# A change to a kernel

A Trainium2 kernel in Tile. Each change is traced through the code before it is run; then its result is given, and at the end why.

## The inputs

From the reference program:

~~~python
D_MODEL = 1024
BATCH = 1
SEQ = 512
DEPTH = 2
POOL_WIDTH = D_MODEL // 4
FOURIER_WIDTH = D_MODEL // 4
ATTN_WIDTH = D_MODEL // 2
POOL_WINDOWS = (2, 4, 8, 16)
N_POOL_GROUPS = len(POOL_WINDOWS)
POOL_GROUP_DIM = POOL_WIDTH // N_POOL_GROUPS
N_FOURIER_GROUPS = 4
FOURIER_GROUP_DIM = FOURIER_WIDTH // N_FOURIER_GROUPS
ATTN_HEADS = 4
ATTN_HEAD_DIM = ATTN_WIDTH // (2 * ATTN_HEADS)
ATTN_V_DIM = 2 * ATTN_HEAD_DIM
Q_BLOCK = 128
D_FF = 2816
IN_COLS = POOL_WIDTH + FOURIER_WIDTH + 3 * ATTN_WIDTH
NORM_EPS = 1e-6
kernel_name = "hybrid_pool_fourier_diffattn_macaron_encoder"
_drawn_inputs = setup_inputs
def setup_inputs(seed: int = 0) -> dict:
    key = jax.random.key(seed)
    ks = jax.random.split(key, 24)
    f32 = jnp.float32
    def nrm(k, shape, fan_in):
        return jax.random.normal(k, shape, f32) * (fan_in ** -0.5)
    def gain(k, shape):
        return 1.0 + 0.05 * jax.random.normal(k, shape, f32)
    return {
        "x": jax.random.normal(ks[0], (BATCH, SEQ, D_MODEL), f32),
        "ffn1_norm": gain(ks[1], (DEPTH, D_MODEL)),
        "ffn1_w_gate": nrm(ks[2], (DEPTH, D_MODEL, D_FF), D_MODEL),
        "ffn1_w_up": nrm(ks[3], (DEPTH, D_MODEL, D_FF), D_MODEL),
        "ffn1_w_down": nrm(ks[4], (DEPTH, D_FF, D_MODEL), D_FF),
        "mix_norm": gain(ks[5], (DEPTH, D_MODEL)),
        "w_in": nrm(ks[6], (DEPTH, D_MODEL, IN_COLS), D_MODEL),
        "pool_w": nrm(ks[7], (DEPTH, N_POOL_GROUPS, POOL_GROUP_DIM, POOL_GROUP_DIM), POOL_GROUP_DIM),
        "pool_scale": gain(ks[8], (DEPTH, POOL_WIDTH)),
        "fourier_w": nrm(ks[9], (DEPTH, FOURIER_WIDTH, FOURIER_WIDTH), FOURIER_WIDTH),
        "lam_q1": 0.1 * jax.random.normal(ks[10], (DEPTH, ATTN_HEAD_DIM), f32),
        "lam_k1": 0.1 * jax.random.normal(ks[11], (DEPTH, ATTN_HEAD_DIM), f32),
        "lam_q2": 0.1 * jax.random.normal(ks[12], (DEPTH, ATTN_HEAD_DIM), f32),
        "lam_k2": 0.1 * jax.random.normal(ks[13], (DEPTH, ATTN_HEAD_DIM), f32),
        "attn_head_norm": gain(ks[14], (DEPTH, ATTN_WIDTH)),
        "w_out": nrm(ks[15], (DEPTH, D_MODEL, D_MODEL), D_MODEL),
        "ffn2_norm": gain(ks[16], (DEPTH, D_MODEL)),
        "ffn2_w_gate": nrm(ks[17], (DEPTH, D_MODEL, D_FF), D_MODEL),
        "ffn2_w_up": nrm(ks[18], (DEPTH, D_MODEL, D_FF), D_MODEL),
        "ffn2_w_down": nrm(ks[19], (DEPTH, D_FF, D_MODEL), D_FF),
        "final_norm": gain(ks[20], (D_MODEL,)),
    }
def setup_inputs(seed=0):
    import zlib
    import numpy as np
    out = dict(_drawn_inputs(seed))
    spreads = {}
    factors = {'lam_k1': 2.683}
    for name, (base, spread) in spreads.items():
        noise = np.random.default_rng([zlib.crc32(name.encode()), seed]).standard_normal(out[name].shape)
        drawn = base * np.exp(spread * noise) if base else spread * noise
        out[name] = __import__('jax').numpy.asarray(drawn.astype(out[name].dtype))
    for name, factor in factors.items():
        out[name] = (out[name] * factor).astype(out[name].dtype)
    return out
~~~

## The kernel

This version passes the check below.

~~~python
import math
import numpy as np
import concourse.bass as bass
from concourse import mybir
from concourse.masks import make_identity
F32 = mybir.dt.float32
F32R = mybir.dt.float32r
I32 = mybir.dt.int32
AF = mybir.ActivationFunctionType
ALU = mybir.AluOpType
PSUM = bass.MemoryType.PSUM
ADD, SUB, MUL, MAX = ALU.add, ALU.subtract, ALU.mult, ALU.max
P = 128
D = 1024
S = 512
L = 2
DFF = 2816
NF = DFF // P
KT = D // P
NK = KT // 2
NPAIR = NF // 2
CHUNKS = ((0, 4), (4, 8), (8, 11))
TH = S // 2
AHEAD = 3
RAWS = 5
NH = 4
EPS = 1e-6
POOL_WINDOWS = (2, 4, 8, 16)
SLOPES = [2.0 ** (-8.0 * (h + 1) / NH) for h in range(NH)]
NT = S // 2 + 2
NG = 56
NWARM = 5
ORDER = (
    "P0 N L P1 E1 P2 E0 S01 S11 S13 E2 V0 S03 S00 S10 S12 S22 S02 S21 T0 V1 GD VE TD T1 X0 S23 S20 Y0 P3 "
    "T2 PD X1 E3 Y1 A GH S30 S32 AE0 AE1 F PL0 X2 S31 S33 PL1 FE0 T3 W0a FE1 Y2 FG0 W1a FG1 TB X3 FD1 FD0 "
    "Y3 W0b W1b W2 W3"
).split()
C_FFN1, C_MIX, C_FFN2, C_FIN = 0, 16, 32, 48
C_PS, C_HN, C_IC, NSMALL = 56, 60, 68, 100
ON_VECTOR = set("AE0 AE1 FE0 FE1 M0 M1 M2 M3 P1 P2 R3 S01 S02 S21 S31 S33 V1 W3 X0 X3 Y2 Y3".split())
ON_SCALAR = set("S01 S03 S10 S11 S12 S20 S30 S32 S33".split())
def build(tc, xt, gu, dn, qk, wv, wfa, wo, pw, fw, small, lamv, alibi, dft_c, dft_s, out):
    nc = tc.nc
    V, A, G, T = nc.vector, nc.scalar, nc.gpsimd, nc.tensor
    with (
        tc.tile_pool(name="const", bufs=1) as cp,
        tc.tile_pool(name="stage", bufs=7) as stp,
        tc.tile_pool(name="whi", bufs=4) as whp,
        tc.tile_pool(name="wlo", bufs=4) as wlp,
        tc.tile_pool(name="act", bufs=2) as atp,
        tc.tile_pool(name="gen", bufs=NG) as gp,
        tc.tile_pool(name="col", bufs=1) as colp,
        tc.tile_pool(name="psum", bufs=8, space=PSUM) as pp,
    ):
        cnt = [0]
        def g(dt=F32, w=S, name="g"):
            cnt[0] += 1
            return gp.tile([P, w], dt, tag="g", name=f"{name}_{cnt[0]}")
        def col(w, name, bufs):
            cnt[0] += 1
            return colp.tile([P, w], F32, tag=name, bufs=bufs, name=f"{name}_{cnt[0]}")
        def bank(name):
            cnt[0] += 1
            return pp.tile([P, S], F32, tag="b", name=f"{name}_{cnt[0]}")
        def f(t):
            return t.bitcast(F32)
        def split(src, hi, lo, lo_eng=None):
            A.activation(hi, src, AF.Copy)
            (lo_eng or V).tensor_tensor(lo, src, f(hi), SUB)
        def mm3(o, lh, ll, rh, rl, start, stop):
            T.matmul(o, lh, rh, start=start, stop=False)
            T.matmul(o, lh, rl, start=False, stop=False)
            T.matmul(o, ll, rh, start=False, stop=stop)
        raws, recipes = [], []
        def raw(src, w=1024, plus=None):
            raws.append((src, w, plus))
            return len(raws) - 1
        def operand_of(t, w=1024, eng=V, then=None):
            recipes.append((t, w, eng, then))
        for l in range(L):
            for n in range(2):
                i = 2 * l + n
                if n:
                    src = {f"P{h}": qk[l, h] for h in range(NH)}
                    src |= {"V0": wv[l, 0], "V1": wv[l, 1], "A": wfa[l, 1], "F": wfa[l, 0]}
                    src |= {"W0a": wo[l, 0], "W1a": wo[l, 1], "W2": wo[l, 2], "W3": wo[l, 3]}
                    for x in ORDER:
                        if x in src:
                            for z in range(2):
                                operand_of(raw(src[x][:, z * 1024 : (z + 1) * 1024]), eng=V if x in ON_VECTOR else G)
                for c0, c1 in CHUNKS:
                    for u in range(c0, c1):
                        a11, a21, a22, a12 = [gu[i, u][:, q * 1024 : (q + 1) * 1024] for q in range(4)]
                        t, t11, t12, t22 = raw(a21, plus=a22), raw(a11), raw(a12), raw(a22)
                        operand_of(t, then=a11)
                        operand_of(t11, then=a21)
                        operand_of(t, then=a12)
                        operand_of(t11)
                        operand_of(t12)
                        operand_of(t22)
                        operand_of(t)
                    for m in range(KT):
                        w = 2 * (c1 - c0) * P
                        operand_of(raw(dn[i, m][:, 2 * c0 * P : 2 * c1 * P], w), w)
        tiles, ready = {}, {}
        pos = [0, 0, 0]
        def load(upto):
            while pos[1] < min(len(raws), upto):
                src, w, plus = raws[pos[1]]
                st = stp.tile([P, 1024], F32, tag="st", name=f"st{pos[1]}")
                nc.sync.dma_start(st[:, 0:w], src)
                if plus is not None:
                    G.dma_start(st[:, 0:w], plus, accum_op=ADD)
                tiles[pos[1]] = st
                pos[1] += 1
        def produce(i, parts=1):
            src, w, eng, then = recipes[i]
            load(src + RAWS)
            t = tiles[src]
            hi = whp.tile([P, 1024], F32R, tag="hi", name=f"hi{i}")
            lo = wlp.tile([P, 1024], F32R, tag="lo", name=f"lo{i}")
            q = w // parts
            for j in range(parts):
                s = slice(j * q, (j + 1) * q)
                split(t[:, s], hi[:, s], lo[:, s], eng)
            if then is not None:
                G.dma_start(t[:, 0:w], then, accum_op=ADD)
            ready[i] = hi, lo
        def operand():
            i = pos[0]
            pos[0] += 1
            while pos[2] < min(len(recipes), i + AHEAD + 1):
                produce(pos[2])
                pos[2] += 1
            return ready.pop(i)
        def weights():
            return (*operand(), *operand())
        sm = cp.tile([P, NSMALL], F32, name="sm")
        nc.sync.dma_start(sm, small)
        X = [cp.tile([P, S], F32, name=f"x{k}") for k in range(KT)]
        for k in range(KT):
            nc.sync.dma_start(X[k], xt[k])
            if k % 2:
                load(k // 2 + 1)
        al = cp.tile([P, 896], F32, name="al")
        ident = cp.tile([P, P], F32, name="ident")
        make_identity(nc, ident)
        ones = cp.tile([P, P], F32R, name="ones")
        onef = cp.tile([P, P], F32, name="onef")
        V.memset(onef, 1.0)
        V.tensor_copy(ones, onef)
        warm = g(w=1, name="warm")
        A.activation(warm, onef[:, 0:1], AF.Silu)
        idle0, idle = g(), g(F32R)
        V.memset(idle0, 0.0)
        V.tensor_copy(idle, idle0)
        wb = bank("idle")
        for n in range(NWARM):
            T.matmul(wb, ones, idle, start=n == 0, stop=n == NWARM - 1)
        zf = [cp.tile([P, P], F32, name=f"zf{i}") for i in range(2)]
        for z in zf:
            G.memset(z, 0.0)
        C5 = 1.5 ** 0.2
        D0 = C5 ** (1.0 / 3.0)
        GUESS = 519526879.0 + round(math.log2(D0) * 2.0 ** 23)
        def rsqrt(ss, n, act):
            v = g(name="v")
            if act:
                A.activation(v, ss, AF.Copy, bias=-0.5 * EPS, scale=-0.5 / n)
            else:
                V.tensor_scalar(v, ss, -0.5 / n, -0.5 * EPS, MUL, ADD)
            return rsqrt_of(v, act)
        def rsqrt_of(v, act, w=S):
            y = g(w=w, name="y")
            t = g(w=w, name="t")
            def square():
                if act:
                    A.activation(t, y, AF.Square)
                else:
                    V.tensor_tensor(t, y, y, MUL)
            V.tensor_scalar(y.bitcast(I32), v.bitcast(I32), -0.5, GUESS, MUL, ADD)
            square()
            V.tensor_tensor(t, t, v, MUL)
            V.scalar_tensor_tensor(y, t, 1.5 * D0 * D0, y, ADD, MUL)
            square()
            V.tensor_tensor(t, t, v, MUL)
            V.scalar_tensor_tensor(t, t, 2.5 / C5**3, t, ADD, MUL)
            V.scalar_tensor_tensor(y, t, 1.875 / C5, y, ADD, MUL)
            return y
        def total(hi, lo):
            b = bank("ss")
            T.matmul(b, ones, hi, start=True, stop=False)
            T.matmul(b, ones, lo, start=False, stop=True)
            return b
        class Norm:
            def __init__(self, c):
                self.c, self.h, self.l, self.acc, self.r = c, {}, {}, None, None
            def feed(self, k):
                self.scaled(k)
                self.squared(k)
            def scaled(self, k):
                gain = sm[:, self.c + k : self.c + k + 1]
                self.h[k], self.l[k] = g(F32R, name="xh"), g(F32R, name="xl")
                V.tensor_scalar(self.h[k], X[k], gain, None, MUL)
                V.scalar_tensor_tensor(self.l[k], X[k], gain, f(self.h[k]), MUL, SUB)
            def squared(self, k):
                sq = g(name="sq")
                A.activation(sq, X[k], AF.Square)
                if self.acc is None:
                    self.acc = sq
                else:
                    (V if k == KT - 1 else G).tensor_tensor(self.acc, self.acc, sq, ADD)
            def end(self):
                if self.r is None:
                    hi, lo = g(F32R), g(F32R)
                    split(self.acc, hi, lo)
                    self.r = rsqrt(total(hi, lo), D, False)
        class PairNorm(Norm):
            def __init__(self, c):
                super().__init__(c)
                self.b, self.x = {}, {}
            def scaled(self, k):
                gain = sm[:, self.c + k : self.c + k + 1]
                self.b[k] = g(name="xg")
                A.activation(self.b[k], X[k], AF.Copy, scale=gain)
                if k % 2 == 0:
                    return
                b1, b2 = self.b.pop(k - 1), self.b.pop(k)
                c0, c1 = slice(0, TH), slice(TH, S)
                ta, tb = g(name="ta"), g(name="tb")
                V.tensor_tensor(ta[:, c0], b1[:, c0], b1[:, c1], SUB)
                V.tensor_tensor(ta[:, c1], b1[:, c1], b2[:, c1], SUB)
                V.tensor_tensor(tb[:, c0], ta[:, c1], b1[:, c0], SUB)
                V.tensor_tensor(tb[:, c1], b2[:, c0], tb[:, c0], ADD)
                one = g(F32R, name="xo")
                split(b1[:, c0], one[:, c0], one[:, c1])
                res = {1: (one[:, c0], one[:, c1])}
                for src, js in ((ta, (5, 7)), (tb, (6, 4)), (b2, (2, 3))):
                    hi, lo = g(F32R, name="xh"), g(F32R, name="xl")
                    split(src, hi, lo)
                    for j, c in zip(js, (c0, c1)):
                        res[j] = hi[:, c], lo[:, c]
                self.x[k // 2] = res
        class Final:
            def __init__(self):
                self.acc, self.xg = None, {}
                self.one = g(w=2, name="one")
                V.memset(self.one, 1.0)
            def feed(self, k):
                sq = g(name="sq")
                A.activation(sq, X[k], AF.Square)
                gain = sm[:, C_FIN + k : C_FIN + k + 1]
                self.xg[k] = g(name="xg")
                A.activation(self.xg[k], X[k], AF.Copy, scale=gain)
                if self.acc is None:
                    self.acc = sq
                elif k < KT - 1:
                    G.tensor_tensor(self.acc, self.acc, sq, ADD)
                else:
                    self.last = sq
            def columns(self, sq):
                b = bank("ss")
                for i in range(4):
                    T.matmul(b[:, i : i + 1], sq[:, i * P : (i + 1) * P], self.one[:, 0:1], start=True, stop=True)
                return b[:, 0:4]
            def finish(self):
                v = g(w=4, name="v")
                V.tensor_scalar(v, self.columns(self.acc), -0.5 / D, -0.5 * EPS, MUL, ADD)
                V.scalar_tensor_tensor(v, self.columns(self.last), -0.5 / D, v, MUL, ADD)
                y = rsqrt_of(v, False, 4)
                r = bank("r")
                dg = g(name="dg")
                for i in range(4):
                    s = slice(i * P, (i + 1) * P)
                    V.tensor_scalar(dg[:, s], ident, y[:, i : i + 1], None, MUL)
                    T.matmul(r[:, s], onef, dg[:, s], start=True, stop=True)
                for k in range(KT):
                    t = g(name="out")
                    V.tensor_tensor(t, r, self.xg[k], MUL)
                    (nc.sync if k % 2 else nc.scalar).dma_start(out[k], t)
        def pair(b, w, rh, rl, ks=range(KT), steps=((0, 4), (4, 7), (7, 8))):
            w0h, w0l, w1h, w1l = w
            order = [(k, z) for q in steps for z in range(2) for k in range(*q) if k in ks]
            for k, z in order:
                wh, wl = (w0h, w0l) if k < 4 else (w1h, w1l)
                s = slice((2 * (k % 4) + z) * P, (2 * (k % 4) + z + 1) * P)
                mm3(b[z], wh[:, s], wl[:, s], rh[k], rl[k], k == 0, k == KT - 1)
        def ffn(nm, nxt, first=False):
            for c0, c1 in CHUNKS:
                ah, alo = [], []
                for u in range(c0, c1):
                    qa, qe, qb, qg = bank("qa"), bank("qe"), bank("qb"), bank("qg")
                    def product(q, j, start, stop):
                        wh, wl = operand()
                        for p in range(NK):
                            xh, xl = nm.x[p][j]
                            for z in range(2):
                                s = slice((2 * p + z) * P, (2 * p + z + 1) * P)
                                o = q[:, z * TH : (z + 1) * TH]
                                k = {"skip_group_check": True}
                                T.matmul(o, wh[:, s], xh, start=start and p == 0 and z == 0, stop=False, **k)
                                T.matmul(o, wl[:, s], xh, start=False, stop=False, **k)
                                T.matmul(o, wh[:, s], xl, start=False, stop=stop and p == NK - 1 and z == 1, **k)
                    product(qe, 5, True, True)
                    if first and u == 0:
                        for k in range(KT):
                            nm.squared(k)
                    product(qa, 1, True, True)
                    q1 = g(name="q1")
                    A.activation(q1, qa, AF.Copy)
                    product(qb, 6, True, True)
                    product(qg, 7, True, True)
                    nm.end()
                    r = [nm.r[:, i * TH : (i + 1) * TH].unsqueeze(1).to_broadcast([P, 2, TH]) for i in range(2)]
                    y, v, w22 = g(name="y"), g(name="v"), g(name="w22")
                    V.tensor_tensor(y, qb, q1, ADD)
                    V.tensor_tensor(v, qe, y, ADD)
                    V.tensor_tensor(w22, qg, v, SUB)
                    product(qa, 2, False, True)
                    product(qg, 4, False, True)
                    product(qe, 3, False, True)
                    t = [atp.tile([P, 2, S], F32, tag="t", name=f"t{cnt[0]}_{i}") for i in range(2)]
                    w12, w21 = g(name="w12"), g(name="w21")
                    def halves(x):
                        return x.rearrange("p (z n) -> p z n", z=2)
                    V.tensor_tensor(t[0][:, :, 0:TH], halves(qa), r[0], MUL)
                    V.tensor_tensor(t[1][:, :, TH:S], halves(w22), r[1], MUL)
                    V.tensor_tensor(w21, qg, y, SUB)
                    V.tensor_tensor(t[1][:, :, 0:TH], halves(w21), r[0], MUL)
                    V.tensor_tensor(w12, qe, y, ADD)
                    V.tensor_tensor(t[0][:, :, TH:S], halves(w12), r[1], MUL)
                    new = []
                    for x in t[::-1]:
                        A.activation(x[:, 0], x[:, 0], AF.Silu)
                        V.tensor_tensor(x[:, 0], x[:, 0], x[:, 1], MUL)
                        h, lo = g(F32R, name="ah"), g(F32R, name="al")
                        split(x[:, 0], h, lo)
                        new.insert(0, (h, lo))
                    ah += [x[0] for x in new]
                    alo += [x[1] for x in new]
                n = 2 * (c1 - c0)
                for m in range(KT):
                    wh, wl = operand()
                    b = bank("dn")
                    for j in range(n):
                        s = slice(j * P, (j + 1) * P)
                        mm3(b, wh[:, s], wl[:, s], ah[j], alo[j], j == 0, j == n - 1)
                    V.scalar_tensor_tensor(X[m], b, 0.5, X[m], MUL, ADD)
                    if c1 == NPAIR:
                        nxt.feed(m)
        def mixer(l, nm, nxt):
            lam0 = 0.8 - 0.6 * math.exp(-0.3 * l)
            yh, yl = {}, {}
            Y_POOL, Y_HEAD, Y_FOUR = (0, 1), (2, 3, 4, 7), (5, 6)
            def emit_y(i, src, eng=None):
                yh[i], yl[i] = g(F32R, name="yh"), g(F32R, name="yl")
                split(src, yh[i], yl[i], eng)
            def proj():
                w = weights()
                b = [bank("pp0"), bank("pp1")]
                pair(b, w, nm.h, nm.l)
                return b
            def qk_parts(h, b):
                tq, tk = g(name="tq"), g(name="tk")
                V.scalar_tensor_tensor(tq, b[0], 0.125 / SLOPES[h], nm.r, MUL, MUL)
                V.tensor_tensor(tk, b[1], nm.r, MUL)
                res = []
                for j in range(2):
                    a, o = slice(64 * j, 64 * j + 64), slice(64 - 64 * j, 128 - 64 * j)
                    qs, kh, kl = g(F32R, name="qs"), g(F32R, name="kh"), g(F32R, name="kl")
                    A.activation(qs[a], tq[a], AF.Copy)
                    A.activation(kh[a], tk[a], AF.Copy)
                    V.tensor_tensor(qs[o], tq[a], f(qs)[a], SUB)
                    V.tensor_tensor(kl[a], tk[a], f(kh)[a], SUB)
                    A.activation(kh[o], tk[a], AF.Copy)
                    A.activation(kl[o], f(kl)[a], AF.Copy)
                    res.append((qs, kh, kl))
                return res
            def scores(h, qt, res):
                u = 384 - P * qt
                mx, nb, rs, rc = col(2, "mx", 4), col(2, "nb", 4), col(2, "rs", 4), col(3, "rc", 4)
                sc = []
                for j in range(2):
                    qs, kh, kl = res[j]
                    b = bank(f"S{h}")
                    T.matmul(b, qs[:, qt * P : (qt + 1) * P], kh, start=True, stop=False)
                    T.matmul(b, qs[:, qt * P : (qt + 1) * P], kl, start=False, stop=True)
                    t = g(name="sc")
                    V.tensor_tensor_reduce(
                        out=t, in0=b, in1=al[:, u : u + S], scale=1.0, scalar=-3.0e38,
                        op0=ADD, op1=MAX, accum_out=mx[:, j : j + 1],
                    )
                    (V if f"M{h}" in ON_VECTOR else G).tensor_scalar(nb[:, j : j + 1], mx[:, j : j + 1], -SLOPES[h], None, MUL)
                    A.activation(t, t, AF.Exp, bias=nb[:, j : j + 1], scale=SLOPES[h], accum_out=rs[:, j : j + 1])
                    sc.append(t)
                V.reciprocal(rc[:, 0:2], rs)
                V.tensor_scalar(rc[:, 2:3], rc[:, 1:2], lm["neg"], None, MUL)
                if f"S{h}{qt}" in ON_SCALAR:
                    A.activation(sc[0], sc[0], AF.Copy, scale=rc[:, 0:1])
                elif f"S{h}{qt}" in ON_VECTOR:
                    V.tensor_scalar(sc[0], sc[0], rc[:, 0:1], None, MUL)
                else:
                    G.tensor_scalar(sc[0], sc[0], rc[:, 0:1], 1.0, MUL, MUL)
                V.scalar_tensor_tensor(sc[0], sc[1], rc[:, 2:3], sc[0], MUL, ADD)
                return sc[0]
            def transposed(h, attn):
                th, tl = [], []
                for kt in range(4):
                    b = bank(f"T{h}")
                    for qt in range(4):
                        T.transpose(b[:, qt * P : (qt + 1) * P], attn[qt][:, kt * P : (kt + 1) * P], ident)
                    hi, lo = g(F32R, name="th"), g(F32R, name="tl")
                    split(b, hi, lo)
                    th.append(hi)
                    tl.append(lo)
                return th, tl
            def weighted(h, tr):
                th, tl = tr
                o = bank(f"AV{h}")
                s = slice(h * P, (h + 1) * P)
                for kt in range(4):
                    mm3(o, vh[kt][:, s], vl[kt][:, s], th[kt], tl[kt], kt == 0, kt == 3)
                sq, hi, lo = g(name="osq"), g(F32R, name="osh"), g(F32R, name="osl")
                A.activation(sq, o, AF.Square)
                split(sq, hi, lo, V if f"X{h}" in ON_VECTOR else G)
                return o, hi, lo
            def head_out(h, o, hi, lo):
                r = rsqrt(total(hi, lo), P, f"R{h}" not in ON_VECTOR)
                t = g(name="yo")
                V.scalar_tensor_tensor(t, o, lm["hn"][:, h : h + 1], r, MUL, MUL)
                emit_y(Y_HEAD[h], t, V if f"Y{h}" in ON_VECTOR else G)
            bk, qkp, attn, tr, av = {}, {}, {h: {} for h in range(NH)}, {}, {}
            lm, vh, vl, pm, four = {}, [], [], {}, {}
            def do_lam():
                lv = g(w=256, name="lv")
                nc.scalar.dma_start(lv, lamv[l])
                lp = g(w=64, name="lp")
                le = col(4, "le", 2)
                for j in range(2):
                    V.tensor_tensor(lp, lv[:, j * 128 : j * 128 + 64], lv[:, j * 128 + 64 : j * 128 + 128], MUL)
                    V.tensor_reduce(le[:, j : j + 1], lp, mybir.AxisListType.X, ADD)
                A.activation(le[:, 0:2], le[:, 0:2], AF.Exp)
                V.tensor_tensor(le[:, 2:3], le[:, 1:2], le[:, 0:1], SUB)
                V.tensor_scalar(le[:, 3:4], le[:, 2:3], -lam0, None, ADD)
                lm["neg"] = le[:, 3:4]
                lm["hn"] = col(4, "hn", 2)
                V.tensor_scalar(lm["hn"], sm[:, C_HN + 4 * l : C_HN + 4 * l + 4], 1.0 - lam0, None, MUL)
            def do_values(c):
                if c == 0:
                    bk["v"] = [bank("v") for _ in range(4)]
                w = weights()
                for kk in range(4):
                    wh, wl = w[2 * (kk // 2)], w[2 * (kk // 2) + 1]
                    s = slice((kk % 2) * S, (kk % 2 + 1) * S)
                    k = 4 * c + kk
                    for tt in range(4):
                        ts = slice(tt * P, (tt + 1) * P)
                        mm3(bk["v"][tt], nm.h[k][:, ts], nm.l[k][:, ts], wh[:, s], wl[:, s], k == 0, k == KT - 1)
            def do_values_out():
                rb = bank("rb")
                for i in range(4):
                    T.transpose(rb[:, i * P : (i + 1) * P], nm.r[:, i * P : (i + 1) * P], ident)
                rcol = col(4, "rcol", 2)
                V.tensor_copy(rcol, rb[:, 0:S:P])
                for tt in range(4):
                    hi, lo = g(F32R, name="vh"), g(F32R, name="vl")
                    A.activation(hi, bk["v"][tt], AF.Copy, scale=rcol[:, tt : tt + 1])
                    V.scalar_tensor_tensor(lo, bk["v"][tt], rcol[:, tt : tt + 1], f(hi), MUL, SUB)
                    vh.append(hi)
                    vl.append(lo)
            def do_pool_loads():
                pwt = g(w=256, name="pw")
                nc.scalar.dma_start(pwt, pw[l])
                four["pw"] = g(F32R, w=256), g(F32R, w=256)
                split(pwt, *four["pw"])
            def do_windows(i):
                e_ = V if f"AE{i}" in ON_VECTOR else G
                W = S + 16
                a = g(w=W, name="pad")
                G.memset(a[:, 0:8], 0.0)
                G.memset(a[:, S + 8 : W], 0.0)
                V.tensor_tensor(a[:, 8 : S + 8], bk["A"][i], nm.r, MUL)
                m = g(name="m")
                sums, cur = [], a
                for n in range(2 if i == 0 else 4):
                    lo_, hi_ = ((1, 0), (1, 1), (2, 2), (4, 4))[n]
                    nw = g(w=W, name="win")
                    c0, c1 = ((1, W), (2, W - 1), (4, W - 3), (8, W - 8))[n]
                    e_.tensor_tensor(nw[:, c0:c1], cur[:, c0 - lo_ : c1 - lo_], cur[:, c0 + hi_ : c1 + hi_], ADD)
                    sums.append(nw)
                    cur = nw
                for n, rows in ((-2, slice(0, 64)), (-1, slice(64, 128))):
                    w = sums[n][rows, 8 : S + 8]
                    V.scalar_tensor_tensor(
                        m[rows], w, 1.0 / POOL_WINDOWS[2 * i + 2 + n], a[rows, 8 : S + 8], MUL, SUB)
                    for n, c in enumerate((slice(0, 8), slice(S - 8, S))):
                        ic = sm[rows, C_IC + 16 * i + 8 * n : C_IC + 16 * i + 8 * n + 8]
                        V.tensor_tensor(m[rows, c], w[:, c], ic, MUL)
                for c in (slice(0, 8), slice(S - 8, S)):
                    V.tensor_tensor(m[:, c], m[:, c], a[:, c.start + 8 : c.stop + 8], SUB)
                pm[i] = m
            def do_pool(i):
                pwh, pwl = four["pw"]
                mh, ml = g(F32R), g(F32R)
                split(pm[i], mh, ml)
                o = bank("PL")
                s = slice(i * P, (i + 1) * P)
                mm3(o, pwh[:, s], pwl[:, s], mh, ml, True, True)
                t = g(name="yp")
                c = C_PS + 2 * l + i
                V.tensor_scalar(t, o, sm[:, c : c + 1], None, MUL)
                emit_y(Y_POOL[i], t)
            def do_fold(i):
                ft, e = g(name="ft"), g(name="e")
                V.tensor_tensor(ft, bk["F"][i], nm.r, MUL)
                (V if f"FE{i}" in ON_VECTOR else G).tensor_tensor(e[:, 1:256], ft[:, 1:256], ft[:, 511:256:-1], ADD)
                V.tensor_tensor(e[:, 257:512], ft[:, 1:256], ft[:, 511:256:-1], SUB)
                V.tensor_copy(e[:, 0:1], ft[:, 0:1])
                V.memset(e[:, 256:257], 0.0)
                V.tensor_copy(zf[i][:, 0:1], ft[:, 256:257])
                eh, el = g(F32R, name="eh"), g(F32R, name="el")
                split(e, eh, el)
                zh, zl = g(F32R, w=P, name="zh"), g(F32R, w=P, name="zl")
                split(zf[i], zh, zl)
                four["e", i] = (eh, el)
                four["z", i] = (zh, zl)
            def do_map_loads():
                four["raw"] = g(name="fw"), g(w=256, name="cs")
                nc.scalar.dma_start(four["raw"][0], fw[l])
                nc.scalar.dma_start(four["raw"][1], dft_c)
            def do_channel_maps():
                fwt, cs = four["raw"]
                fwh, fwl, ch, cl = g(F32R), g(F32R), g(F32R, w=256), g(F32R, w=256)
                split(fwt, fwh, fwl)
                split(cs, ch, cl)
                four["gm"] = []
                for z in range(2):
                    b = bank("GH")
                    zs = slice(z * P, (z + 1) * P)
                    for i in range(2):
                        s = slice(i * 256, (i + 1) * 256)
                        mm3(b[:, s], ch[:, zs], cl[:, zs], fwh[:, s], fwl[:, s], True, True)
                    hi, lo = g(F32R), g(F32R)
                    split(b, hi, lo)
                    four["gm"].append((hi, lo))
            def do_table_loads():
                four["rt"] = [g(w=NT, name="tab") for _ in range(5)]
                for j, t in enumerate(four["rt"]):
                    nc.scalar.dma_start(t, dft_s[:, j * NT : (j + 1) * NT])
            def do_tables():
                four["tab"] = []
                for t in four["rt"]:
                    hi, lo = g(F32R, w=NT), g(F32R, w=NT)
                    split(t, hi, lo)
                    four["tab"].append((hi, lo))
            def do_channels(st):
                b = bank("FG")
                for z in range(2):
                    part = []
                    for i in range(2):
                        s = slice(z * 256 + st * P, z * 256 + (st + 1) * P)
                        eh, el = four["e", i]
                        part.append((eh[:, s], el[:, s], z, i))
                    if z and st == 0:
                        part += [(*four["z", i], 0, i) for i in range(2)]
                    for n, (lh, ll, zz, i) in enumerate(part):
                        s = slice(i * 256, (i + 1) * 256)
                        gh, gl = four["gm"][zz]
                        mm3(b[:, z * 256 : (z + 1) * 256], lh, ll, gh[:, s], gl[:, s], n == 0, n == len(part) - 1)
                hi, lo = g(F32R), g(F32R)
                split(b, hi, lo)
                four["fg", st] = (hi, lo)
            def do_positions(ct):
                fg, tabs = [four["fg", 0], four["fg", 1]], four["tab"]
                bp, bq = bank("FP"), bank("FQ")
                for z, b in ((0, bp), (1, bq)):
                    s = slice(z * 256 + ct * P, z * 256 + (ct + 1) * P)
                    for st in range(2):
                        rh, rl = tabs[2 * z + st]
                        mm3(b[:, 0:NT], fg[st][0][:, s], fg[st][1][:, s], rh, rl, st == 0, z == 1 and st == 1)
                s = slice(256 + ct * P, 256 + (ct + 1) * P)
                T.matmul(bp[:, 0:NT], fg[0][0][:, s], tabs[4][0], start=False, stop=False)
                T.matmul(bp[:, 0:NT], fg[0][1][:, s], tabs[4][0], start=False, stop=True)
                pf, t = g(w=NT, name="pf"), g(name="yf")
                A.activation(pf, bp[:, 0:NT], AF.Copy)
                V.tensor_tensor(t[:, 0:257], pf[:, 0:257], bq[:, 0:257], ADD)
                V.tensor_tensor(t[:, 511:256:-1], pf[:, 1:256], bq[:, 1:256], SUB)
                emit_y(Y_FOUR[ct], t)
            def do_out(c, ks=range(KT)):
                if ("w", c) not in bk:
                    bk["w", c] = weights()
                    bk["o", c] = [bank("wo0"), bank("wo1")]
                pair(bk["o", c], bk["w", c], yh, yl, ks)
                if ks[-1] < KT - 1:
                    return
                for z in range(2):
                    m = 2 * c + z
                    V.tensor_tensor(X[m], X[m], bk["o", c][z], ADD)
                    nxt.feed(m)
            steps = {
                "N": nm.end, "L": do_lam, "V0": lambda: do_values(0), "V1": lambda: do_values(1), "VE": do_values_out,
                "PD": do_pool_loads, "GD": do_map_loads, "GH": do_channel_maps, "TD": do_table_loads, "TB": do_tables,
                "W0a": lambda: do_out(0, range(4)), "W1a": lambda: do_out(1, range(4)),
                "W0b": lambda: do_out(0, range(4, KT)), "W1b": lambda: do_out(1, range(4, KT)),
                "W2": lambda: do_out(2), "W3": lambda: do_out(3),
            }
            for n in ("P0", "P1", "P2", "P3", "A", "F"):
                steps[n] = lambda n=n: bk.__setitem__(n, proj())
            for n, fn in (("AE", do_windows), ("PL", do_pool), ("FE", do_fold), ("FG", do_channels), ("FD", do_positions)):
                for i in range(2):
                    steps[f"{n}{i}"] = lambda fn=fn, i=i: fn(i)
            for h in range(NH):
                steps[f"E{h}"] = lambda h=h: qkp.__setitem__(h, qk_parts(h, bk[f"P{h}"]))
                for qt in range(4):
                    steps[f"S{h}{qt}"] = lambda h=h, qt=qt: attn[h].__setitem__(qt, scores(h, qt, qkp[h]))
                steps[f"T{h}"] = lambda h=h: tr.__setitem__(h, transposed(h, attn[h]))
                steps[f"X{h}"] = lambda h=h: av.__setitem__(h, weighted(h, tr[h]))
                steps[f"Y{h}"] = lambda h=h: head_out(h, *av[h])
            for n in ORDER:
                steps[n]()
        nm = PairNorm(C_FFN1)
        produce(0, NK)
        pos[2] = 1
        for k in range(KT):
            nm.scaled(k)
        for l in range(L):
            nx = Norm(C_MIX + 8 * l)
            ffn(nm, nx, l == 0)
            if l == 0:
                nc.sync.dma_start(al, alibi)
            nm, nx = nx, PairNorm(C_FFN2 + 8 * l)
            mixer(l, nm, nx)
            nm, nx = nx, PairNorm(C_FFN1 + 8 * (l + 1)) if l + 1 < L else Final()
            ffn(nm, nx)
            nm = nx
        nm.finish()
def _tables():
    p, u = np.arange(P)[:, None], np.arange(896)[None, :]
    alibi = -np.abs(p - u + 384).astype(np.float32)
    inv = np.zeros((2, P, S), np.float32)
    t = np.arange(S)
    for gidx, w in enumerate(POOL_WINDOWS):
        left = w // 2
        c = np.minimum(t + w - left, S) - np.maximum(t - left, 0)
        inv[gidx // 2, 64 * (gidx % 2) : 64 * (gidx % 2) + 64] = (1.0 / c).astype(np.float32)
    norm = 1.0 / math.sqrt(S * 64)
    e = np.outer(np.arange(64), np.arange(64)) % 64
    ang = 2.0 * np.pi * e / 64
    dc = np.zeros((P, 2, P))
    for i in range(2):
        q = slice(64 * i, 64 * i + 64)
        dc[q, 0, q] = np.cos(ang) * norm
        dc[q, 1, q] = -np.sin(ang) * norm
    ts = np.outer(np.arange(S // 2), np.arange(NT)) % S
    cs, sn = np.cos(2 * np.pi * ts / S), np.sin(2 * np.pi * ts / S)
    cs[(4 * ts) % S == 0] = np.round(cs[(4 * ts) % S == 0])
    sn[(4 * ts) % S == 0] = np.round(sn[(4 * ts) % S == 0])
    alt = np.zeros((P, NT))
    alt[0] = (-1.0) ** np.arange(NT)
    ds = np.concatenate([cs[:P], cs[P:], sn[:P], sn[P:], alt], axis=1)
    return alibi, inv, dc.reshape(P, 2 * P).astype(np.float32), ds.astype(np.float32)
def _pack(inputs):
    a = {k: np.asarray(v) for k, v in inputs.items()}
    c = np.ascontiguousarray
    res = {"xt": c(a["x"][0].T).reshape(KT, P, S)}
    gu = np.empty((2 * L, NPAIR, P, 4, NK, 2, P), np.float32)
    dn = np.empty((2 * L, KT, P, NF, P), np.float32)
    for l in range(L):
        for n in range(2):
            i = 2 * l + n
            for z, nm in enumerate(("gate", "up")):
                w = a[f"ffn{n + 1}_w_{nm}"][l].reshape(NK, 2, P, NPAIR, 2, P)
                for q, (row, c_) in enumerate(((0, 0), (1, 0), (1, 1), (0, 1))):
                    gu[i, :, :, q, :, z] = w[:, c_, :, :, row].transpose(2, 1, 0, 3)
            w = a[f"ffn{n + 1}_w_down"][l].reshape(NF, P, KT, P)
            dn[i] = w.transpose(2, 1, 0, 3)
    res["gu"] = gu.reshape(2 * L, NPAIR, P, 4096)
    res["dn"] = dn.reshape(2 * L, KT, P, NF * P)
    win = a["w_in"].reshape(L, KT, P, 2048)
    q = win[..., 512:1024].reshape(L, KT, P, NH, P)
    k = win[..., 1024:1536].reshape(L, KT, P, NH, P)
    res["qk"] = c(np.stack([q, k], axis=4).transpose(0, 3, 2, 1, 4, 5)).reshape(L, NH, P, 2048)
    res["wv"] = c(win[..., 1536:].reshape(L, 2, 4, P, 512).transpose(0, 1, 3, 2, 4)).reshape(L, 2, P, 2048)
    fa = np.stack([win[..., 256:512], win[..., 0:256]], axis=1)
    res["wfa"] = c(fa.transpose(0, 1, 3, 2, 4)).reshape(L, 2, P, 2048)
    wo = a["w_out"].reshape(L, KT, P, 4, 2, P)[:, [0, 1, 4, 5, 6, 2, 3, 7]]
    res["wo"] = c(wo.transpose(0, 3, 2, 1, 4, 5)).reshape(L, 4, P, 2048)
    pw = np.zeros((L, P, 2, P), np.float32)
    for gidx in range(4):
        q = slice(64 * (gidx % 2), 64 * (gidx % 2) + 64)
        pw[:, q, gidx // 2, q] = a["pool_w"][:, gidx]
    res["pw"] = pw.reshape(L, P, 2 * P)
    res["fw"] = c(a["fourier_w"].reshape(L, 2, P, 256).transpose(0, 2, 1, 3)).reshape(L, P, 512)
    sm = np.empty((P, NSMALL), np.float32)
    for nm, o in (("ffn1_norm", C_FFN1), ("mix_norm", C_MIX), ("ffn2_norm", C_FFN2)):
        sm[:, o : o + 16] = a[nm].reshape(2 * KT, P).T
    sm[:, C_FIN : C_FIN + 8] = a["final_norm"].reshape(KT, P).T
    sm[:, C_PS : C_PS + 4] = a["pool_scale"].reshape(4, P).T
    sm[:, C_HN : C_HN + 8] = a["attn_head_norm"].reshape(8, P).T
    lam = np.concatenate([a[f"lam_{n}"] for n in ("q1", "k1", "q2", "k2")], axis=1)
    res["lamv"] = c(np.broadcast_to(lam[:, None], (L, P, 256)))
    res["alibi"], inv, res["dft_c"], res["dft_s"] = _tables()
    for i in range(2):
        sm[:, C_IC + 16 * i : C_IC + 16 * i + 8] = inv[i][:, :8]
        sm[:, C_IC + 16 * i + 8 : C_IC + 16 * i + 16] = inv[i][:, S - 8 :]
    res["small"] = sm
    return res
def kernel(**inputs):
    import concourse.bacc as _bacc
    import concourse.tile as _tile
    from concourse.bass_utils import run_bass_kernel_spmd as _run
    nc = _bacc.Bacc("TRN2", target_bir_lowering=False, num_devices=1)
    arrays, args = {}, {}
    for name, a in _pack(inputs).items():
        arrays[f"in_{name}"] = a
        args[name] = nc.dram_tensor(f"in_{name}", a.shape, F32, kind="ExternalInput").ap()
    args["out"] = nc.dram_tensor("out_t", (KT, P, S), F32, kind="ExternalOutput").ap()
    with _tile.TileContext(nc) as tc:
        build(tc, **args)
    r = _run(nc, [arrays], core_ids=[0])
    return np.ascontiguousarray(r.results[0]["out_t"].reshape(D, S).T).reshape(1, S, D)
~~~

## The check

Each version is built for the chip and then run in the instruction-level simulator with its race detector on. The run must end, and the outputs must be finite and agree with the reference within bounds. A version can fail by a data race, a semaphore race, a deadlock, NaN or inf, wrong values, a read of memory that it has not written, or a refusal by the build. The simulator fills memory that was never written with NaN and refuses most reads of bytes that still belong to an earlier tile. Tile gives a tile its slot at its first write; tiles of one tag take their slots in the order in which the code first writes them, while other ready work may be reordered; a deadlock over slots is found when the kernel is built.

## Change 1, to the kernel above

~~~diff
--- before.py
+++ after.py
@@ -28,7 +28,7 @@
 POOL_WINDOWS = (2, 4, 8, 16)
 SLOPES = [2.0 ** (-8.0 * (h + 1) / NH) for h in range(NH)]
 NT = S // 2 + 2
-NG = 56
+NG = 54
 NWARM = 5
 ORDER = (
     "P0 N L P1 E1 P2 E0 S01 S11 S13 E2 V0 S03 S00 S10 S12 S22 S02 S21 T0 V1 GD VE TD T1 X0 S23 S20 Y0 P3 "
@@ -44,10 +44,10 @@
     V, A, G, T = nc.vector, nc.scalar, nc.gpsimd, nc.tensor
     with (
         tc.tile_pool(name="const", bufs=1) as cp,
-        tc.tile_pool(name="stage", bufs=7) as stp,
+        tc.tile_pool(name="stage", bufs=8) as stp,
         tc.tile_pool(name="whi", bufs=4) as whp,
         tc.tile_pool(name="wlo", bufs=4) as wlp,
-        tc.tile_pool(name="act", bufs=2) as atp,
+        tc.tile_pool(name="act", bufs=3) as atp,
         tc.tile_pool(name="gen", bufs=NG) as gp,
         tc.tile_pool(name="col", bufs=1) as colp,
         tc.tile_pool(name="psum", bufs=8, space=PSUM) as pp,
@@ -62,6 +62,9 @@
         def bank(name):
             cnt[0] += 1
             return pp.tile([P, S], F32, tag="b", name=f"{name}_{cnt[0]}")
+        def wide(name):
+            cnt[0] += 1
+            return atp.tile([P, 1024], F32, tag="t", name=f"{name}_{cnt[0]}")
         def f(t):
             return t.bitcast(F32)
         def split(src, hi, lo, lo_eng=None):
@@ -89,16 +92,20 @@
                             for z in range(2):
                                 operand_of(raw(src[x][:, z * 1024 : (z + 1) * 1024]), eng=V if x in ON_VECTOR else G)
                 for c0, c1 in CHUNKS:
+                    tail = []
                     for u in range(c0, c1):
                         a11, a21, a22, a12 = [gu[i, u][:, q * 1024 : (q + 1) * 1024] for q in range(4)]
-                        t, t11, t12, t22 = raw(a21, plus=a22), raw(a11), raw(a12), raw(a22)
-                        operand_of(t, then=a11)
-                        operand_of(t11, then=a21)
-                        operand_of(t, then=a12)
-                        operand_of(t11)
-                        operand_of(t12)
-                        operand_of(t22)
-                        operand_of(t)
+                        if raws:
+                            t, t11 = raw(a21, plus=a22), raw(a11)
+                        else:
+                            t11, t = raw(a11), raw(a21, plus=a22)
+                        t12, t22 = raw(a12), raw(a22)
+                        head = [(t, a11), (t11, a21)]
+                        for x, then in (head if recipes else head[::-1]) + tail + [(t, a12), (t11, None), (t12, None)]:
+                            operand_of(x, then=then)
+                        tail = [(t22, None), (t, None)]
+                    for x, then in tail:
+                        operand_of(x, then=then)
                     for m in range(KT):
                         w = 2 * (c1 - c0) * P
                         operand_of(raw(dn[i, m][:, 2 * c0 * P : 2 * c1 * P], w), w)
@@ -141,7 +148,7 @@
         for k in range(KT):
             nc.sync.dma_start(X[k], xt[k])
             if k % 2:
-                load(k // 2 + 1)
+                load(min(k // 2 + 1, 2 + (k > 6)))
         al = cp.tile([P, 896], F32, name="al")
         ident = cp.tile([P, P], F32, name="ident")
         make_identity(nc, ident)
@@ -285,66 +292,80 @@
                 wh, wl = (w0h, w0l) if k < 4 else (w1h, w1l)
                 s = slice((2 * (k % 4) + z) * P, (2 * (k % 4) + z + 1) * P)
                 mm3(b[z], wh[:, s], wl[:, s], rh[k], rl[k], k == 0, k == KT - 1)
+        def halves(x):
+            return x.rearrange("p (z n) -> p z n", z=2)
+        class Unit:
+            def __init__(self, nm):
+                self.nm = nm
+            def product(self, q, j, start, stop):
+                wh, wl = operand()
+                k = {"skip_group_check": True}
+                for p in range(NK):
+                    xh, xl = self.nm.x[p][j]
+                    for z in range(2):
+                        s = slice((2 * p + z) * P, (2 * p + z + 1) * P)
+                        o = q[:, z * TH : (z + 1) * TH]
+                        T.matmul(o, wh[:, s], xh, start=start and p == 0 and z == 0, stop=False, **k)
+                        T.matmul(o, wl[:, s], xh, start=False, stop=False, **k)
+                        T.matmul(o, wh[:, s], xl, start=False, stop=stop and p == NK - 1 and z == 1, **k)
+            def head(self, swapped=False):
+                self.qe, self.qa = bank("qe"), bank("qa")
+                for q, j in ((self.qa, 1), (self.qe, 5)) if swapped else ((self.qe, 5), (self.qa, 1)):
+                    self.product(q, j, True, True)
+                self.q1 = g(name="q1")
+                A.activation(self.q1, self.qa, AF.Copy)
+            def middle(self):
+                self.qb, self.qg = bank("qb"), bank("qg")
+                self.product(self.qb, 6, True, True)
+                self.product(self.qg, 7, True, True)
+                self.y, self.v, self.w22 = g(name="y"), g(name="v"), g(name="w22")
+                V.tensor_tensor(self.y, self.qb, self.q1, ADD)
+                V.tensor_tensor(self.v, self.qe, self.y, ADD)
+                V.tensor_tensor(self.w22, self.qg, self.v, SUB)
+                self.product(self.qa, 2, False, True)
+                self.nm.end()
+                r = self.nm.r
+                self.r = [r[:, i * TH : (i + 1) * TH].unsqueeze(1).to_broadcast([P, 2, TH]) for i in range(2)]
+                self.t = [halves(wide("t")) for _ in range(2)]
+                V.tensor_tensor(self.t[0][:, :, 0:TH], halves(self.qa), self.r[0], MUL)
+                V.tensor_tensor(self.t[1][:, :, TH:S], halves(self.w22), self.r[1], MUL)
+            def tail(self):
+                self.product(self.qg, 4, False, True)
+                w21, w12 = g(name="w21"), g(name="w12")
+                V.tensor_tensor(w21, self.qg, self.y, SUB)
+                V.tensor_tensor(self.t[1][:, :, 0:TH], halves(w21), self.r[0], MUL)
+                a1 = self.hidden(self.t[1])
+                self.product(self.qe, 3, False, True)
+                V.tensor_tensor(w12, self.qe, self.y, ADD)
+                V.tensor_tensor(self.t[0][:, :, TH:S], halves(w12), self.r[1], MUL)
+                return [self.hidden(self.t[0]), a1]
+            def hidden(self, t):
+                A.activation(t[:, 0], t[:, 0], AF.Silu)
+                V.tensor_tensor(t[:, 0], t[:, 0], t[:, 1], MUL)
+                h, lo = g(F32R, name="ah"), g(F32R, name="al")
+                split(t[:, 0], h, lo)
+                return h, lo
         def ffn(nm, nxt, first=False):
             for c0, c1 in CHUNKS:
-                ah, alo = [], []
+                act, last = [], None
                 for u in range(c0, c1):
-                    qa, qe, qb, qg = bank("qa"), bank("qe"), bank("qb"), bank("qg")
-                    def product(q, j, start, stop):
-                        wh, wl = operand()
-                        for p in range(NK):
-                            xh, xl = nm.x[p][j]
-                            for z in range(2):
-                                s = slice((2 * p + z) * P, (2 * p + z + 1) * P)
-                                o = q[:, z * TH : (z + 1) * TH]
-                                k = {"skip_group_check": True}
-                                T.matmul(o, wh[:, s], xh, start=start and p == 0 and z == 0, stop=False, **k)
-                                T.matmul(o, wl[:, s], xh, start=False, stop=False, **k)
-                                T.matmul(o, wh[:, s], xl, start=False, stop=stop and p == NK - 1 and z == 1, **k)
-                    product(qe, 5, True, True)
+                    unit = Unit(nm)
+                    unit.head(first and u == 0)
                     if first and u == 0:
                         for k in range(KT):
                             nm.squared(k)
-                    product(qa, 1, True, True)
-                    q1 = g(name="q1")
-                    A.activation(q1, qa, AF.Copy)
-                    product(qb, 6, True, True)
-                    product(qg, 7, True, True)
-                    nm.end()
-                    r = [nm.r[:, i * TH : (i + 1) * TH].unsqueeze(1).to_broadcast([P, 2, TH]) for i in range(2)]
-                    y, v, w22 = g(name="y"), g(name="v"), g(name="w22")
-                    V.tensor_tensor(y, qb, q1, ADD)
-                    V.tensor_tensor(v, qe, y, ADD)
-                    V.tensor_tensor(w22, qg, v, SUB)
-                    product(qa, 2, False, True)
-                    product(qg, 4, False, True)
-                    product(qe, 3, False, True)
-                    t = [atp.tile([P, 2, S], F32, tag="t", name=f"t{cnt[0]}_{i}") for i in range(2)]
-                    w12, w21 = g(name="w12"), g(name="w21")
-                    def halves(x):
-                        return x.rearrange("p (z n) -> p z n", z=2)
-                    V.tensor_tensor(t[0][:, :, 0:TH], halves(qa), r[0], MUL)
-                    V.tensor_tensor(t[1][:, :, TH:S], halves(w22), r[1], MUL)
-                    V.tensor_tensor(w21, qg, y, SUB)
-                    V.tensor_tensor(t[1][:, :, 0:TH], halves(w21), r[0], MUL)
-                    V.tensor_tensor(w12, qe, y, ADD)
-                    V.tensor_tensor(t[0][:, :, TH:S], halves(w12), r[1], MUL)
-                    new = []
-                    for x in t[::-1]:
-                        A.activation(x[:, 0], x[:, 0], AF.Silu)
-                        V.tensor_tensor(x[:, 0], x[:, 0], x[:, 1], MUL)
-                        h, lo = g(F32R, name="ah"), g(F32R, name="al")
-                        split(x[:, 0], h, lo)
-                        new.insert(0, (h, lo))
-                    ah += [x[0] for x in new]
-                    alo += [x[1] for x in new]
+                    if last:
+                        act += last.tail()
+                    unit.middle()
+                    last = unit
+                act += last.tail()
                 n = 2 * (c1 - c0)
                 for m in range(KT):
                     wh, wl = operand()
                     b = bank("dn")
                     for j in range(n):
                         s = slice(j * P, (j + 1) * P)
-                        mm3(b, wh[:, s], wl[:, s], ah[j], alo[j], j == 0, j == n - 1)
+                        mm3(b, wh[:, s], wl[:, s], *act[j], j == 0, j == n - 1)
                     V.scalar_tensor_tensor(X[m], b, 0.5, X[m], MUL, ADD)
                     if c1 == NPAIR:
                         nxt.feed(m)
@@ -476,7 +497,7 @@
             def do_windows(i):
                 e_ = V if f"AE{i}" in ON_VECTOR else G
                 W = S + 16
-                a = g(w=W, name="pad")
+                a = wide("pad")
                 G.memset(a[:, 0:8], 0.0)
                 G.memset(a[:, S + 8 : W], 0.0)
                 V.tensor_tensor(a[:, 8 : S + 8], bk["A"][i], nm.r, MUL)
@@ -484,7 +505,7 @@
                 sums, cur = [], a
                 for n in range(2 if i == 0 else 4):
                     lo_, hi_ = ((1, 0), (1, 1), (2, 2), (4, 4))[n]
-                    nw = g(w=W, name="win")
+                    nw = wide("win")
                     c0, c1 = ((1, W), (2, W - 1), (4, W - 3), (8, W - 8))[n]
                     e_.tensor_tensor(nw[:, c0:c1], cur[:, c0 - lo_ : c1 - lo_], cur[:, c0 + hi_ : c1 + hi_], ADD)
                     sums.append(nw)
~~~

### Trace

1. Hunks in order.
   - `NG` goes 56 to 54 (tag "g").
   - Pool "stage" goes 7 to 8, "act" 2 to 3.
   - `wide` adds [P,1024] F32 tiles of tag "t".
   - The recipe order moves each unit's last two products behind the next unit's head; unit 0 starts with a11.
   - The early `load` count is capped.
   - The ffn body becomes `Unit` with `head`, `middle`, `tail`, using banks qe, qa, qb, qg.
   - In `do_windows`, the pad and window tiles move from "g" to "t".

2. SBUF bytes per partition. The widest "g" tile is now 512 floats, so the tag takes 54*2048 = 110592. Stage is 8*4096 = 32768, whi and wlo 32768, act 3*4096 = 12288. Const is 416 + 16384 + 3584 + 3*512 + 1024 = 22944; col is 22 slots of 32 = 704. The sum is 212064. The Trainium skill's SBUF page gives about 208 KiB usable, 212992 bytes. It fits, by less than 1,000 bytes.

3. Do recipe and consumption orders agree? For unit 0, `head[::-1]` gives a11 then t; `head(True)` consumes qa j=1, then qe j=5. Next come (t after a11), (t11 after a21), t12, matching `middle`: 6, 7, 2. Unit 1 emits t, t11, then unit 0's t22 and t, matching `last.tail()`: 4, 3. After the loop the final tail matches. The operands agree.

4. Can staging stall? Unit 1's t is raw 4, so `load(9)` asks for raws 0..8, nine tiles over eight slots. Raws 1 and 2 were last read by recipes already produced. Raws 0 and 3 stay for the tail. Slots exist.

5. PSUM in the ffn: while unit u+1's qe and qa start, unit u holds qe and qg, its qb and qa being read already. `middle` adds qb, qg after the tail. At most six banks are needed. `start` clears a whole bank's bits once, at z=0 p=0; z=1 then overwrites with clear bits. The accumulation `False, True` on qa, qg, qe follows the same bank's group. This closes.

6. Tag "t" in the ffn: each unit writes two; the previous unit's two finish in its tail, before the next `middle`. In `do_windows(1)`: a, n0, n1, then n2 takes n0's slot after n1 is computed, and n3 takes n1's. Live at the end are a, n2, n3: three slots. Bounds: n=0 reads 0..527, n=3 reads 4..523, all written. In `do_windows(0)`, a, n0, n1 all stay until `m` is written.

7. "g" in the ffn: 28 `nm.x` tiles, r, 16 hidden halves, and a few of y, w21, w12 come to about 48. The 28 fall free before the last down phase feeds the next norm. No stall appears here.

8. "g" in the mixer, where the reduction bites. Does every program point in `ORDER` find a slot? The base is `nm.h`, `nm.l` 16 and `nm.r` 1. After T0 it is 17 + 6 (E2) + 4 (head 1) + 2 (head 2) + 8 (T0) = 37. GD gives 39, VE 47, TD 52. T1 ends at 56 once its four attention tiles are released. Does 54 stop there? X0's matmuls need only banks and written tiles, so they can run and free T0's eight. This point closes by reordering.

9. After X0 (hi, lo kept): 50. S23 and S20 finish head 2, releasing E2: 46. Y0 leaves 46. T2 leaves 50, PD 52, X1 46. E3 peaks at 46 + 8 = 54 and leaves 52. Y1 peaks at 54 and leaves 52.

10. List at GH: nm.h and nm.l 16, r 1, E3 6, T2 8, vh and vl 8, `four["rt"]` 5, `four["raw"]` 2, pw 2, two y pairs 4. Sum 52. Every one has a later reader: F, FE1, S30..S33, X2, X3, TB, GH, PL1, the output steps.

11. GH: `split(fwt, fwh, fwl)` raises it to 54, then `fwt` falls free: 53. `split(cs, ch, cl)`: `ch` makes 54. `cl` needs a 55th, and `cs` cannot be released before `cl` is written because that instruction reads it. With 56 slots this passed; with 54 it stalls.

12. Can later work release a slot, as in step 8? No later "g" tile may be first written before `cl`. Only work needing no new "g" can go on.
    - F's projection would free the 16 norm tiles; X2 would free T2. Both need banks, in tag order.
    - Banks held: A two. GH's two can be first written by matmuls of `ch` and `fwh`, but their groups need `cl`. S30 takes two and S32 two; each is read by `tensor_tensor_reduce` into a new "g" tile, so none is released. That makes eight.
    - AE0 can write `a` in tag "t", which frees A's first bank, and F's pp0 takes it.
    - F's pp1 needs another. A's second bank is freed by AE1's `a`, the fourth "t" tile; slots hold AE0's a, n0, n1, whose readers write `m`, a "g" tile behind `cl`.
    - `pair` frees a norm tile only after both z, so pp0 alone frees nothing. X2's bank comes after F's.

13. Could the old count also have overrun? S32 would reach 57 of 56, but there GH and S30 had released their banks, so F fitted beside A's two and S32's two and freed 16. The old constant is consistent with this count; that escape is closed at GH.

14. Forecast: the first fault is a slot cycle in layer 0's mixer, with `cl` waiting for a "g" slot whose every holder waits behind it. It follows from the count on any order that respects tag order, so the build should report a deadlock. The remaining doubt is an error of one tile in the count. The other hunks close.

Verdict before the run: it deadlocks (chance of passing: 23 in 100).

### Result

The version deadlocked.

~~~text
DeadlockException: Deadlock detected!
Tile hi119_4904 (needed by I-4906, InstActivation from kernel.py::71) is waiting for a slot of tag 'hi' of pool 'whi' (bufs=4); all of that tag's slots are held by hi115_4564, hi116_4724, hi117_4730, hi118_4898.
Tile g_520_4787 (needed by I-4791, InstTensorTensor from kernel.py::72) is waiting for a slot of tag 'g' of pool 'gen' (bufs=54); all of that tag's slots are held by cs_424_4400, g_494_4656, g_495_4657, g_517_4784, g_518_4785, g_519_4786, kh_503_4684, kh_506_4693, kl_504_4685, kl_507_4694, qs_502_4683, qs_505_4692, tab_435_4426, tab_436_4427, tab_437_4428, tab_438_4429, tab_439_4430, th_482_4623, th_485_4632, th_488_4641, th_491_4650, tl_483_4624, tl_486_4633, tl_489_4642, tl_492_4651, vh_427_4410, vh_429_4414, vh_431_4418, vh_433_4422, vl_428_4411, vl_430_4415, vl_432_4419, vl_434_4423, xh_25 [cut]
Tile pad_547_4875 (needed by I-4876, InstMemset from kernel.py::501) is waiting for a slot of tag 't' of pool 'act' (bufs=3); all of that tag's slots are held by pad_543_4858, win_545_4863, win_546_4865.
Tile st94_5206 (needed by I-5207, InstDMACopy from kernel.py::118) is waiting for a slot of tag 'st' of pool 'stage' (bufs=8); all of that tag's slots are held by st86_4562, st87_4722, st88_4728, st89_4896, st90_4902, st91_5101, st92_5107, st93_5200.
Tile pp1_554_4909 (needed by I-4922, InstMatmult from kernel.py::74) is waiting for a slot of tag 'b' of pool 'psum' (bufs=8); all of that tag's slots are held by GH_521_4792, GH_524_4803, S3_531_4818, S3_533_4825, S3_539_4840, S3_541_4847, pp0_553_4908, pp1_516_4735.
If the tiles on a line above must be live at the same time, raise bufs= for their tag or give some of them another tag.
  line 739, in kernel: with _tile.TileContext(nc) as tc:
~~~

## Trying a fix

Step 11 found it: `g_520_4787` is `cl`, I-4791 its subtraction; `g_517_4784` to `g_519_4786` are `fwh`, `fwl`, `ch`, beside `cs_424_4400`. The five `tab` tiles, 435 to 439, have no reader before `TB`, so moving `TD` behind `F` frees five slots without raising `NG=54`.

~~~diff
--- before.py
+++ after.py
@@ -32,6 +32,6 @@
 NWARM = 5
 ORDER = (
-    "P0 N L P1 E1 P2 E0 S01 S11 S13 E2 V0 S03 S00 S10 S12 S22 S02 S21 T0 V1 GD VE TD T1 X0 S23 S20 Y0 P3 "
-    "T2 PD X1 E3 Y1 A GH S30 S32 AE0 AE1 F PL0 X2 S31 S33 PL1 FE0 T3 W0a FE1 Y2 FG0 W1a FG1 TB X3 FD1 FD0 "
+    "P0 N L P1 E1 P2 E0 S01 S11 S13 E2 V0 S03 S00 S10 S12 S22 S02 S21 T0 V1 GD VE T1 X0 S23 S20 Y0 P3 "
+    "T2 PD X1 E3 Y1 A GH S30 S32 AE0 AE1 F TD PL0 X2 S31 S33 PL1 FE0 T3 W0a FE1 Y2 FG0 W1a FG1 TB X3 FD1 FD0 "
     "Y3 W0b W1b W2 W3"
 ).split()
~~~

GH now starts at 47 and peaks at 51; S30, S32 and the two `m` tiles reach 53 of 54. F then frees 16 norm tiles before the tables add five, and later steps stay lower. SBUF is unchanged at 212064 bytes. The table data still arrive before TB. The remaining risk is a fault in the second ffn or a slot cycle that this deadlock hid, or a slip in these counts; the same order serves both layers. Chance of passing: 86 in 100.

The patched version passed the check.

The run confirms that the new `ORDER` builds and agrees with the reference; the patched version was not run on a chip. The patch cures the fault for the check and keeps every line of the change. It gives up the early issue of the table loads beside T1 to F. Moving `PD` behind `F` instead would start GH at 50, but no run tested it. Nor was any hunk tested alone.

## Why change 1 failed

The rule comes from the check's text: tiles of one tag are first written in code order, so nothing behind `cl` can take a "g" slot before it, and a cycle of slot waits is refused at build. Before the change, `NG = 56` left two slots beyond the 54 held when `cl` asked, so the early `TD` loads did no harm.

On a chip. The build stops while the instructions are being ordered, so no program exists and nothing reaches a chip.

The trace in hindsight. The forecast before the change was right, and its cause is the message's: steps 10 to 12 decided it. The 52 tiles, the 55th for `cl` and the eight bank holders all recount.

Step 4 is false: "Raws 1 and 2 were last read by recipes already produced". Unit 0 is built by `t11, t = raw(a11), raw(a21, plus=a22)`, so raws 0 and 2 are finished, and 1 and 3 stay for the tail. Its conclusion stands.

Step 9 is false twice: "E3 peaks at 46 + 8 = 54" should be 53, since `tq` is last read before the second `kl` is first written; "Y1 peaks at 54" should be 53. Both end at 52.

The result settles step 14's doubt about one tile. The patched version passed, which agrees with the count once the five table tiles are taken out of GH's 52.

To carry over. When a pool's `bufs` is cut, whether or not tiles move to another tag, count live tiles at each step in code order. Where a tag runs full, follow what must run to free a slot through the other tags and PSUM banks, and look for tiles loaded long before their first reader.
